# A change to a kernel

A Trainium2 kernel in Tile. Each change is traced through the code before it is run; then its result is given, and at the end why.

## The inputs

From the reference program:

~~~python
D_MODEL = 1024
BATCH = 1
SEQ = 1024
DEPTH = 1
N_MEM = 256
Q_BLOCK = 128
RMS_EPS = 1e-6
NEG_INF = -1e30
ROPE_THETA = 10000.0
POS_OFFSET_MAX = 1024
DIFF_HEADS = 8
DIFF_HALF_DIM = 32
DIFF_V_DIM = 2 * DIFF_HALF_DIM
DIFF_QK_WIDTH = DIFF_HEADS * 2 * DIFF_HALF_DIM
DIFF_WIDTH = DIFF_HEADS * DIFF_V_DIM
MLA_HEADS = 8
MLA_Q_RANK = 256
MLA_KV_RANK = 128
MLA_NOPE_DIM = 64
MLA_ROPE_DIM = 32
MLA_QK_DIM = MLA_NOPE_DIM + MLA_ROPE_DIM
MLA_V_DIM = 64
MLA_WIDTH = MLA_HEADS * MLA_V_DIM
MIX_WIDTH = DIFF_WIDTH + MLA_WIDTH
IN_SPLITS = (DIFF_QK_WIDTH,
             2 * DIFF_QK_WIDTH,
             2 * DIFF_QK_WIDTH + DIFF_WIDTH,
             2 * DIFF_QK_WIDTH + DIFF_WIDTH + MLA_Q_RANK,
             2 * DIFF_QK_WIDTH + DIFF_WIDTH + MLA_Q_RANK + MLA_KV_RANK)
IN_PROJ_WIDTH = IN_SPLITS[-1] + MLA_ROPE_DIM
MEM_HEADS = 4
MEM_HEAD_DIM = 128
MEM_WIDTH = MEM_HEADS * MEM_HEAD_DIM
N_GROUPS = 4
EXPERTS_PER_GROUP = 8
N_EXPERTS = N_GROUPS * EXPERTS_PER_GROUP
def setup_inputs(seed=0):
    out = dict(first_inputs(seed))
    for name, value in second_inputs(seed + 1).items():
        if name != "x":
            out[name + "_2"] = value
    return out
def setup_inputs(seed=0):
    import zlib
    import numpy as np
    out = dict(_drawn_inputs(seed))
    spreads = {}
    factors = {'diff_lambda_k2': 7.369,
     'norm_cross_g': 5.804,
     'norm_mem_g': 4.333,
     'b_group_router': 11.488,
     'b_expert_router': 3.342,
     'fox_q_gain_2': 7.179,
     'fox_k_gain_2': 8.0,
     'mlstm_i_bias_2': 200.0,
     'mlstm_h_gain_2': 4.057,
     'swa_q_gain_2': 8.0,
     'swa_k_gain_2': 8.0,
     'swa_sinks_2': 200.0,
     'rel_bias_2': 3.206}
    for name, (base, spread) in spreads.items():
        noise = np.random.default_rng([zlib.crc32(name.encode()), seed]).standard_normal(out[name].shape)
        drawn = base * np.exp(spread * noise) if base else spread * noise
        out[name] = jnp.asarray(drawn.astype(out[name].dtype))
    for name, factor in factors.items():
        out[name] = (out[name] * factor).astype(out[name].dtype)
    return out
~~~

## The kernel

This version passes the check below. Parts that the changes do not touch are left out, as marked.

~~~python
import math
from fractions import Fraction
from contextlib import ExitStack
import numpy as np
import concourse.bass as bass
import concourse.tile as tile
from concourse import mybir
from concourse._compat import with_exitstack
F32 = mybir.dt.float32
F32R = mybir.dt.float32r
I32 = mybir.dt.int32
U32 = mybir.dt.uint32
AF = mybir.ActivationFunctionType
OP = mybir.AluOpType
# ... lines 15 to 17 left out
P = 128
S = 1024
# ... lines 20 to 33 left out
def _gain_cols():
    col = 0
    for name, width in (
        ("norm_mix_g", 8), ("norm_cross_g", 8), ("norm_mem_g", 8), ("norm_ffn_g", 8),
# ... lines 38 to 46 left out
class K:
    def __init__(self, ctx, tc, a, out):
# ... lines 49 to 52 left out
        self.cp = ep(tc.tile_pool(name="cp", bufs=1))
        self.wp = ep(tc.tile_pool(name="wp", bufs=2))
        self.dp = ep(tc.tile_pool(name="dram", bufs=1, space=DRAM))
        self.pp = ep(tc.tile_pool(name="pp", bufs=2, space=PSUM))
# ... lines 57 to 60 left out
    def t(self, pool, shape, dt=F32, tag=None, bufs=None):
        return pool.tile(shape, dt, name=self.nm(tag), tag=tag, bufs=bufs)
    def ps(self, tag="mm", shape=(P, 512), bufs=None):
        return self.pp.tile(list(shape), F32, name=self.nm(tag), tag=tag, bufs=2)
    def hi(self, out, x):
        self.nc.scalar.copy(out, x)
    def lo(self, out, x, h, eng=None):
        (eng or self.nc.vector).tensor_tensor(out, x, h.bitcast(F32), op=OP.subtract)
    def load_w(self, src, kc, f):
        nc = self.nc
        out = []
        for c0 in range(0, kc, 4):
            n = min(4, kc - c0)
            raw = self.t(self.wp, [P, 4, P], tag="wraw", bufs=3)[:, :n, :f]
            nc.sync.dma_start(raw, src[c0 * P:(c0 + n) * P, :].rearrange("(c p) f -> p c f", p=P))
            h = self.t(self.wp, [P, 4, P], F32R, tag="whi", bufs=4)[:, :n, :f]
            self.hi(h, raw)
            l = self.t(self.wp, [P, 4, P], F32R, tag="wlo", bufs=4)[:, :n, :f]
            self.lo(l, raw, h, nc.gpsimd)
            out += [(h[:, i], l[:, i]) for i in range(n)]
        return out
    def mm3(self, out, pairs):
        n = len(pairs)
        for i, ((lh, ll), (rh, rl)) in enumerate(pairs):
            self.nc.tensor.matmul(out, lh, rh, start=(i == 0), stop=False)
            self.nc.tensor.matmul(out, lh, rl, start=False, stop=False)
            self.nc.tensor.matmul(out, ll, rh, start=False, stop=(i == n - 1))
    def consts(self):
# ... lines 89 to 95 left out
        for name, src, m in (("identr", "ident", 1.0), ("nmaskr", "cmask", -1.0), ("nonesr", "ones", -1.0)):
            c[name] = self.t(cp, [P, P], F32R, tag=name)
            nc.vector.tensor_scalar(c[name], c[src], m, None, op0=OP.mult)
# ... lines 99 to 101 left out
    def rstd(self, pool, ss, scale, extra=1.0, eps=EPS, den=None):
# ... lines 103 to 105 left out
        if den is None:
            V.tensor_scalar(v, ss, scale, eps, op0=OP.mult, op1=OP.add)
        else:
            V.scalar_tensor_tensor(t, den, eps, den, op0=OP.mult, op1=OP.mult)
# ... lines 110 to 119 left out
        ps = self.ps(tag)[:, :nb * k]
# ... lines 121 to 125 left out
        ps = self.ps(tag)[:, :n * P]
# ... lines 127 to 129 left out
    def norm_part(self, pool, xs, gain, t0, w, hh, hl, half=512, sqb=3, tag="T"):
        nc = self.nc
        nch = len(xs)
        sl = slice(t0, t0 + w)
        acc = None
        for c in range(nch):
            sq = self.t(pool, [P, half], tag="sq", bufs=sqb)[:, :w]
            nc.scalar.activation(sq, xs[c][:, sl], AF.Square)
            if acc is not None:
                nc.vector.tensor_tensor(sq, sq, acc, op=OP.add)
            acc = sq
        r = self.rows(self.rstd(pool, self.sums(acc, self.c["ones"][:, 0:1], tag), 1.0 / (nch * P)), tag)
        for c in range(nch):
            if hl is None:
                nc.vector.scalar_tensor_tensor(hh[c][:, sl], xs[c][:, sl], self.g(gain, c), r, op0=OP.mult, op1=OP.mult)
                continue
            y = self.t(pool, [P, half], tag="ny", bufs=2)[:, :w]
            nc.vector.scalar_tensor_tensor(y, xs[c][:, sl], self.g(gain, c), r, op0=OP.mult, op1=OP.mult)
            self.hi(hh[c][:, sl], y)
            self.lo(hl[c][:, sl], y, hh[c][:, sl], nc.gpsimd if c % 2 else nc.vector)
    def proj_t(self, w, hh, hl, m, ntok, sink):
        kc = len(hh)
        for t0 in range(0, ntok, 512):
            n = min(512, ntok - t0)
            ps = self.ps()[:m, :n]
            self.mm3(ps, [(w[c], (hh[c][:, t0:t0 + n], hl[c][:, t0:t0 + n])) for c in range(kc)])
            sink(ps, t0, n)
    def split_scaled(self, th, tl, x, c):
        c = float(np.float32(c))
        self.nc.scalar.activation(th, x, AF.Copy, scale=c)
        self.nc.vector.scalar_tensor_tensor(tl, x, c, th.bitcast(F32), op0=OP.mult, op1=OP.subtract)
    def split_sink(self, th, tl):
        def f(ps, t0, n):
            self.hi(th[:, t0:t0 + n], ps)
            self.lo(tl[:, t0:t0 + n], ps, th[:, t0:t0 + n])
        return f
    def first(self):
# ... lines 167 to 169 left out
        self.mix = [self.dp.tile([P, S], F32, name=f"mix{j}") for j in range(4)]
# ... lines 171 to 173 left out
        with ExitStack() as aes:
# ... lines 175 to 177 left out
            with tc.tile_pool(name="xp1", bufs=2) as xp:
                for t0 in range(0, S, 512):
                    xs = []
                    for c in range(8):
                        x = self.t(xp, [P, 512], tag=f"x{c}", bufs=2)
                        nc.sync.dma_start(x, a["xT"][c * P:(c + 1) * P, t0:t0 + 512])
                        xs.append(x)
                    self.norm_part(xp, xs, "norm_mix_g", 0, 512, *([y[:, t0:t0 + 512] for y in z] for z in (hh, hl)))
            sp = des.enter_context(tc.tile_pool(name="dsp", bufs=1, side="right"))
            ap = aes.enter_context(tc.tile_pool(name="dap", bufs=2))
# ... lines 188 to 204 left out
            with tc.tile_pool(name="mlad", bufs=1, side="right") as mp:
                self.mark("mlapre")
                self.mla_proj(mp)
# ... lines 208 to 210 left out
            self.xs = [self.x[:, c] for c in range(8)]
# ... lines 212 to 222 left out
            tp = mes.enter_context(tc.tile_pool(name="outt", bufs=1, side="right"))
            self.mark("wout2")
            mn = [self.mla_norm(tp, mo, 0)]
        with tc.tile_pool(name="outn", bufs=1) as np_:
# ... lines 227 to 236 left out
        pqi = self.t(pool, [P, NB], I32, tag="pqi", bufs=1)
        nc.sync.dma_start(pqi, a["positions"].rearrange("o (b p) -> p (o b)", p=P))
        npq = self.t(pool, [P, NB], tag="npq", bufs=1)
        nc.vector.tensor_copy(npq, pqi)
        nc.vector.tensor_scalar(npq, npq, -1.0, None, op0=OP.mult)
        return posk, npq
    def mla_norm(self, tp, mo, t0, pool=None):
        mh, ml = ([self.t(pool or tp, [P, 512], F32R, tag=f"{n}{c}", bufs=1) for c in range(4)] for n in ("mlh", "mll"))
        self.norm_part(tp, [m[:, t0:t0 + 512] for m in mo], "mla_out_g", 0, 512, mh, ml, sqb=2)
        return mh, ml
# ... lines 247 to 266 stand in the diff
            w = self.load_w(a["w_out"][512:1024, c * P:(c + 1) * P], 4, P)
            ps = self.ps()
            self.mm3(ps, [(w[i], (mn[0][i], mn[1][i])) for i in range(4)])
            nc.vector.tensor_tensor(self.xs[c][:, t0:t0 + 512], ps, self.xs[c][:, t0:t0 + 512], op=OP.add)
    def lam_const(self):
        nc, cp = self.nc, self.cp
        col, _ = GAINS["lam"]
        g = self.c["gains"]
        pr = self.t(cp, [32, 2], tag="lampr")
        nc.vector.tensor_tensor(pr[:, 0:1], g[0:32, col:col + 1], g[0:32, col + 1:col + 2], op=OP.mult)
        nc.vector.tensor_tensor(pr[:, 1:2], g[0:32, col + 2:col + 3], g[0:32, col + 3:col + 4], op=OP.mult)
        ps = self.ps()[:, :2]
        nc.tensor.matmul(ps, self.c["ones"][0:32, :], pr, start=True, stop=True)
# ... lines 280 to 282 left out
        nc.vector.scalar_tensor_tensor(lam, e[:, 1:2], 0.6 - 0.8, e[:, 0:1], op0=OP.add, op1=OP.subtract)
        return lam
    def latents(self, hh, hl, sp):
        nc, a = self.nc, self.a
        for f0, f in ((0, P), (P, P), (2 * P, P), (3 * P, 64)):
            w = self.load_w(a["w_lat"][:, f0:f0 + f], 8, f)
            def sink(ps, t0, n):
                y = self.t(sp, [P, 512], tag="lat", bufs=1)
                nc.scalar.copy(y[:f, :n], ps)
                nc.sync.dma_start(self.lat[f0:f0 + f, t0:t0 + n], y[:f, :n])
            self.proj_t(w, hh, hl, f, S, sink)
# ... lines 294 to 307 stand in the diff
                        self.split_scaled(th[r], tl[r], ps[r], -(32 ** -0.5) * 2.0 ** (2 * j + h + 1))
                else:
                    self.hi(th, ps)
                    self.lo(tl, ps, th)
                for r, src in enumerate((th, tl, th, tl) if nmq == "q" else (th, th, tl, tl)):
# ... lines 313 to 320 stand in the diff
        posk, npq = pos
        qd, kd, vd = d
        opair = self.t(sp, [P, S], tag="opair", bufs=1)
        den = self.row_sums(sp)
        for h in range(2):
            slope = 2.0 ** -(2 * j + h + 1)
            stk = []
            for m in range(2):
                for n, x in (("q", qd), ("k", kd)):
                    s = self.t(sp, [P, S], F32R, tag=f"s{n}{m}", bufs=2)
                    nc.sync.dma_start(s.bitcast(F32), x[2 * h + m])
                    stk.append(s)
            vs = self.head_values(sp, vd, h)
            for g in range(4):
                pth, ptl = self.pt_chunks(sp, 2 * g + 2)
                for i in range(2):
                    qb = 2 * g + i
                    nk = (qb + 1) * P
                    dist = self.t(sp, [P, S], tag="dist", bufs=2)
                    nc.scalar.activation(dist[:, :nk], posk[:, :nk], AF.Abs, bias=npq[:, qb:qb + 1])
                    nc.gpsimd.tensor_tensor(dist[:, qb * P:nk], dist[:, qb * P:nk], self.c["cmask"], op=OP.add)
                    st = self.t(sp, [P, 4], tag="st", bufs=6)
                    pr = []
                    for m in range(2):
                        sps = self.ps("S", (P, S), 2)
                        for k0 in range(0, nk, 512):
                            kn = min(512, nk - k0)
                            nc.tensor.matmul(sps[:, k0:k0 + kn], stk[2 * m][:, qb * P:(qb + 1) * P], stk[2 * m + 1][:, k0:k0 + kn], start=True, stop=True)
                        p = self.t(sp, [P, S], tag="p", bufs=4)
                        V.tensor_tensor_reduce(p[:, :nk], sps[:, :nk], dist[:, :nk], slope, 3e38, OP.add, OP.min, st[:, m:m + 1])
                        nc.scalar.activation(p[:, :nk], p[:, :nk], AF.Exp, scale=-1.0, bias=st[:, m:m + 1], accum_out=(den[:, qb, h:h + 1], st[:, 2:3])[m])
                        pr.append(p)
# ... lines 353 to 359 stand in the diff
            self.pv(*late)
        self.head_norm(opair, "diff_out_g", sp, 1.0 - 0.2, den.rearrange("p b h -> p (b h)"), tags=("p", 4))
        nc.sync.dma_start(self.mix[j], opair)
    def rope_tables(self, pool, tp):
        nc, a, V = self.nc, self.a, self.nc.vector
        pi = self.t(tp, [P, NB], I32, tag="ra")
        nc.sync.dma_start(pi, a["positions"].rearrange("o (b p) -> p (o b)", p=P))
        pf = self.t(tp, [P, NB], tag="rf")
        V.tensor_copy(pf, pi)
        fr = self.t(tp, [P, 32], tag="rfr")
# ... lines 370 to 380 left out
        for i, c in enumerate(TWO_PI):
# ... lines 382 to 394 left out
        for name, x in (("cos", n), ("sin", ang)):
# ... lines 396 to 398 left out
            for q in range(2):
# ... lines 400 to 402 left out
                nc.scalar.copy(y[:, q * 512:(q + 1) * 512], ps)
            out.append(y)
        return out
    def mla_proj(self, tp):
# ... lines 407 to 415 left out
        for t0 in range(0, S, 512):
            self.norm_part(tp, lat[2:], "mla_kv_norm_g", t0, 512, [ckh], [ckl], sqb=2, tag="mm")
            self.norm_part(tp, lat[:2], "mla_q_norm_g", t0, 512, cqh, cql, sqb=2, tag="mm")
        def to_dram(dst, rows, th, tl):
            for i, x in enumerate((th, tl)):
                nc.sync.dma_start(dst[i], x[rows].bitcast(F32))
        def pair(w, sh, sl, dst, j, scale):
            th, tl = (self.t(tp, [P, S], F32R, tag=n) for n in ("mth", "mtl"))
            def sink(ps, t0, n):
                self.split_scaled(th[:, t0:t0 + n], tl[:, t0:t0 + n], ps, scale)
            self.proj_t(w, sh, sl, P, S, sink if scale != 1.0 else self.split_sink(th, tl))
            to_dram(dst[:, 2 * j:2 * j + 2, 0:64], slice(0, P), th, tl)
        def keys(j):
            pair(self.load_w(a["w_ukv"][:, j * P:(j + 1) * P], 1, P), [ckh], [ckl], self.mk, j, 1.0)
        def queries(j):
            pair(self.load_w(a["w_uq"][:, j * P:(j + 1) * P], 2, P), cqh, cql, self.mq, j, sc)
        wv = self.load_wide(a["w_ukv"][:, 512:1024])
        for tt in range(NB):
# ... lines 434 to 440 stand in the diff
            nc.sync.dma_start(self.mv[:, tt], vs.rearrange("p h a d -> p h (a d)").bitcast(F32))
        cos, sin = self.rope_tables(tp, tp)
        kp, ks = (self.t(tp, [32, S], tag=f"lat{i}") for i in range(2))
        nc.sync.dma_start(kp, self.lat[384:416, :])
        nc.sync.dma_start(ks, self.lat[416:448, :])
        V.tensor_tensor(kp, kp, cos[0:32], op=OP.mult)
        V.tensor_tensor(ks, ks, sin[0:32], op=OP.mult)
        V.tensor_tensor(kp, kp, ks, op=OP.add)
        th, tl = (self.t(tp, [P, S], F32R, tag=n) for n in ("mth", "mtl"))
        self.hi(th[0:32], kp)
        self.lo(tl[0:32], kp, th[0:32])
        for n in range(8):
            to_dram(self.mk[:, n, 64:96], slice(0, 32), th, tl)
        for g in range(2):
            w0 = self.load_w(a["w_uq"][:, 512 + g * P:512 + (g + 1) * P], 2, P)
            w1 = self.load_w(a["w_uq"][:, 768 + g * P:768 + (g + 1) * P], 2, P)
            y = self.t(tp, [P, S], tag="qpy")
            self.proj_t(w0, cqh, cql, P, S, lambda ps, t0, n: V.tensor_tensor(y[:, t0:t0 + n], ps, cos[:, t0:t0 + n], op=OP.mult))
            def sink(ps, t0, n):
                z = self.t(tp, [P, 512], tag="qpz")
                V.tensor_tensor(z, ps, sin[:, t0:t0 + n], op=OP.mult)
                V.tensor_tensor(y[:, t0:t0 + n], y[:, t0:t0 + n], z, op=OP.add)
            self.proj_t(w1, cqh, cql, P, S, sink)
            th, tl = (self.t(tp, [P, S], F32R, tag=n) for n in ("mth", "mtl"))
            self.split_scaled(th, tl, y, sc)
            to_dram(self.mq[:, 4 * g:4 * g + 4, 64:96], slice(0, P), th, tl)
# ... lines 467 to 469 left out
    def mla_pair(self, sp, j, dst):
        nc, c, V = self.nc, self.c, self.nc.vector
        den = self.row_sums(sp)
        for h in range(2):
# ... lines 474 to 478 left out
                    nc.sync.dma_start(s.bitcast(F32), x[i, n])
                    stk.append(s)
            qh, ql, kh, kl = stk
            vs = self.head_values(sp, self.mv, n)
            def scores(sps, qb, k0, kn):
                q = slice(qb * P, qb * P + P)
                last = k0 + kn == (qb + 1) * P
                o = sps[:, k0:k0 + kn]
                nc.tensor.matmul(o, qh[:, q], kh[:, k0:k0 + kn], start=True, stop=False)
                nc.tensor.matmul(o, qh[:, q], kl[:, k0:k0 + kn], start=False, stop=False)
# ... lines 489 to 495 stand in the diff
        self.ck = self.dp.tile([2, 4, P, 256], F32, name="ckd")
        self.cv = self.dp.tile([2, 2, P, 512], F32, name="cvd")
        with tc.tile_pool(name="memp", bufs=1, side="right") as mp:
            mh, ml = ([self.t(mp, [P, 256], F32R, tag=f"{n}{c}") for c in range(8)] for n in ("mh", "ml"))
            ms = []
            for c in range(8):
# ... lines 502 to 514 stand in the diff
            pv = [self.ps(), self.ps()]
            for c in range(8):
                wh, wl = self.load_wide(a["w_mem_kv"][c * P:(c + 1) * P, 512:1024])
                for i in range(2):
                    sl = slice(i * P, i * P + P)
                    for n, (l, r) in enumerate(((mh[c], wh), (mh[c], wl), (ml[c], wh))):
                        nc.tensor.matmul(pv[i], l[:, sl], r, start=(c == 0 and n == 0), stop=(c == 7 and n == 2))
            for i in range(2):
                store(self.cv[:, i], pv[i], 512)
    def cross(self):
        self.mark("crossq")
        nc, tc, a, c = self.nc, self.tc, self.a, self.c
        with ExitStack() as es:
            cp = es.enter_context(tc.tile_pool(name="crp", bufs=1))
            kh, kl = ([self.t(cp, [P, 256], F32R, tag=f"{n}{h}") for h in range(4)] for n in ("ckh", "ckl"))
            vh, vl = ([self.t(cp, [P, 512], F32R, tag=f"{n}{h}") for h in range(2)] for n in ("cvh", "cvl"))
            for src, parts in ((self.ck, (kh, kl)), (self.cv, (vh, vl))):
                for i in range(2):
                    for h, x in enumerate(parts[i]):
                        nc.sync.dma_start(x.bitcast(F32), src[i, h])
            q = {}
            with tc.tile_pool(name="chp", bufs=1, side="right") as hp:
                for t0 in range(0, S, 512):
                    hh, hl = ([self.t(hp, [P, 512], F32R, tag=f"{n}{i}", bufs=1) for i in range(8)] for n in ("hh", "hl"))
                    self.norm_part(hp, [x[:, t0:t0 + 512] for x in self.xs], "norm_cross_g", 0, 512, hh, hl)
                    qh, ql = q[t0] = [[self.t(cp, [P, 512], F32R, tag=f"{n}{t0}{h}") for h in range(4)] for n in ("cqh", "cql")]
                    for h in range(4):
                        w = self.load_w(a["w_mem_q"][:, h * P:(h + 1) * P], 8, P)
                        self.proj_t(w, hh, hl, P, 512, lambda ps, _, n: self.split_scaled(qh[h], ql[h], ps, P ** -0.5))
            sp = es.enter_context(tc.tile_pool(name="csp", bufs=2))
            for t0 in range(0, S, 512):
# ... lines 546 to 548 left out
                for g in range(2):
                    pth, ptl = self.pt_chunks(sp, 8, 4)
                    for i in range(2):
                        qs = slice((2 * g + i) * P, (2 * g + i + 1) * P)
                        sps = self.ps("S", (P, S), 2)
                        for h in range(4):
                            self.mm3(sps[:, h * 256:(h + 1) * 256], [((qh[h][:, qs], ql[h][:, qs]), (kh[h], kl[h]))])
# ... lines 556 to 558 left out
                        nc.vector.tensor_reduce(st[:, 0:4], sps.rearrange("p (h k) -> p h k", h=4), axis=AX.X, op=OP.max, negate=True)
                        for h in range(4):
                            sl = slice(h * 256, (h + 1) * 256)
                            nc.scalar.activation(p[:, sl], sps[:, sl], AF.Exp, bias=st[:, h:h + 1], accum_out=st[:, 4 + h:5 + h])
                        nc.vector.reciprocal(st[:, 8:12], st[:, 4:8])
                        nc.gpsimd.tensor_tensor(p4, p4, st[:, 8:12, None].to_broadcast([P, 4, 256]), op=OP.mult)
                        self.transp(p, S, pth, ptl, i * P)
                    for h in range(4):
                        o = self.ps("T")[:, :256]
                        for kb in range(2):
                            v = slice(h * P, h * P + P)
                            i = 2 * h + kb
                            for n, (l, r) in enumerate(((vh[kb], pth), (vl[kb], pth), (vh[kb], ptl))):
                                nc.tensor.matmul(o, l[:, v], r[i // 4][:, i % 4], start=(kb == 0 and n == 0), stop=(kb == 1 and n == 2))
                        qs = slice(g * 256, (g + 1) * 256)
                        self.hi(oh[h][:, qs], o)
                        self.lo(ol[h][:, qs], o, oh[h][:, qs])
                self.mark("wmemo")
                for i in range(8):
                    w = self.load_w(a["w_mem_o"][:, i * P:(i + 1) * P], 4, P)
                    ps = self.ps()
                    self.mm3(ps, [(w[h], (oh[h], ol[h])) for h in range(4)])
                    nc.vector.tensor_tensor(self.xs[i][:, t0:t0 + 512], ps, self.xs[i][:, t0:t0 + 512], op=OP.add)
# ... lines 582 to 604 left out
    def route(self, pool, rp, lg):
# ... lines 606 to 619 left out
        den = self.t(rp, [P, NB, 1], tag="den")
        V.tensor_tensor(den, pk[0], pk[1], op=OP.add)
        V.reciprocal(den, den)
        wt = self.t(rp, [P, NB, 2], tag="wt")
        wm = self.t(pool, [P, NB, 2], tag="wm")
        for k in range(2):
            V.tensor_tensor(wt[:, :, k:k + 1], pk[k], den, op=OP.mult)
            V.tensor_tensor(wt[:, :, k:k + 1], wt[:, :, k:k + 1], gg, op=OP.mult)
        of = [self.t(rp, [P, NB, 4, 8], tag=f"of{k}") for k in range(2)]
# ... lines 629 to 638 left out
        off = self.t(rp, [P, NB + 1, 32], tag="off")
        V.memset(off[:, 0], 0.0)
        t3 = tot.rearrange("p (t e) -> p t e", e=32)
        for t in range(NB):
            V.tensor_tensor(off[:, t + 1], off[:, t], t3[:, t], op=OP.add)
        pos = self.t(rp, [P, NB, 32], tag="pos")
        V.tensor_tensor(pos, pin.rearrange("p (t e) -> p t e", e=32), off[:, 0:NB], op=OP.add)
        nov = self.t(rp, [P, 32, 7], tag="nov7")
        m7 = c["m128"]
        V.tensor_tensor(nov, off[:, NB, :, None].to_broadcast([P, 32, 7]), m7[:, None, :].to_broadcast([P, 32, 7]), op=OP.is_gt)
# ... lines 649 to 706 left out
    def expert(self, ep, idx, wgu, wd, hrow):
# ... lines 708 to 722 left out
        tp = self.ps("T")
# ... lines 724 to 726 left out
        nc.scalar.copy(ht.rearrange("p c t -> p (c t)"), tp[:, :256])
        y = self.t(ep, [P, D], tag="y", bufs=2)
        yp = self.ps("S", (P, S), 2)
# ... lines 730 to 732 left out
        nc.scalar.copy(y, yp)
        return y
    def moe(self):
# ... lines 736 to 740 left out
        with ExitStack() as es:
            wpool = es.enter_context(tc.tile_pool(name="moew", bufs=3))
            with tc.tile_pool(name="moeh", bufs=1) as hp:
                hf = [self.t(hp, [P, S], tag=f"hf{i}") for i in range(8)]
                for t0 in range(0, S, 512):
                    self.norm_part(hp, self.xs, "norm_ffn_g", t0, 512, hf, None)
# ... lines 747 to 762 left out
                for tt in range(NB):
                    row = self.t(hp, [P, D], tag="row", bufs=2)
                    for q in range(2):
# ... lines 766 to 768 left out
                        nc.scalar.copy(row[:, q * 512:(q + 1) * 512], tp)
# ... lines 770 to 785 left out
            with tc.For_i(0, n, 1) as ob:
# ... lines 787 to 800 left out
                for i in range(8):
                    for t0 in range(0, S, 512):
                        ps = self.ps()
                        nc.tensor.matmul(ps, y[:, i * P:(i + 1) * P], it[:, t0:t0 + 512], start=True, stop=True)
                        nc.vector.tensor_tensor(self.xs[i][:, t0:t0 + 512], ps, self.xs[i][:, t0:t0 + 512], op=OP.add)
    def combine_norm(self, tp, hh, hl):
# ... lines 807 to 815 left out
        for t0 in range(0, S, 512):
# ... lines 817 to 849 left out
            V.scalar_tensor_tensor(t, sb[:, :, 0], EPS, sb[:, :, 1], op0=OP.mult, op1=OP.add)
            r = self.rows(self.rstd(tp, t, 1.0 / D, eps=EPS * EPS), "T")
            sl = slice(t0, t0 + 512)
            for n in range(8):
                y = self.t(tp, [P, 512], tag="ny", bufs=3)
                V.scalar_tensor_tensor(y, self.xs[n][:, sl], g12[:, n:n + 1], r, op0=OP.mult, op1=OP.mult)
                self.hi(hh[n][:, sl], y)
                self.lo(hl[n][:, sl], y, hh[n][:, sl], nc.gpsimd if n % 2 else V)
        for t0, s1 in zip((0, 512), first):
            r = self.rows(self.rstd(tp, s1, 1.0 / D), "T")
            for n in range(8):
# ... lines 861 to 867 stand in the diff
                qb = 2 * g + i
                nk = (qb + 1) * P
# ... lines 870 to 876 stand in the diff
        self.pv(*late)
    def pt_chunks(self, sp, nkb, bufs=3):
        n = (nkb + 3) // 4
        return tuple([self.t(sp, [P, 4, 256], F32R, tag=tag, bufs=bufs) for _ in range(n)] for tag in ("pth", "ptl"))
    def load_wide(self, src):
        nc = self.nc
        f = src.shape[1]
        raw = self.t(self.wp, [P, 512], tag="wraw", bufs=3)[:, :f]
        nc.sync.dma_start(raw, src)
        h = self.t(self.wp, [P, 512], F32R, tag="whi", bufs=4)[:, :f]
        self.hi(h, raw)
# ... lines 888 to 894 stand in the diff
            kn = min(4, nkb - k0)
            tp = self.ps("T")
            for i in range(kn):
# ... lines 898 to 905 stand in the diff
        for pt in (pth, ptl):
            for kb in range(nkb):
                q0 = P if kb == nkb - 1 else 0
                nc.tensor.matmul(o[:, q0:256], vs[:, kb], pt[kb // 4][:, kb % 4, q0:256], start=(pt is pth and kb == 0), stop=(pt is ptl and kb == nkb - 1))
        tmp = self.t(pool, [64, 256], tag="otmp", bufs=1)
        nc.scalar.copy(tmp, o[64:128, :256])
        nc.vector.tensor_tensor(dst, o[0:64, :256], tmp, op=OP.add)
    def head_rows(self, y, r, tag):
        self.nc.vector.tensor_copy(y.rearrange("p (b d) -> p b d", d=64), r[:, :, None].to_broadcast([P, 2 * NB, 64]))
        yield
        for t0 in range(0, S, 512):
# ... lines 917 to 919 left out
            yield slice(t0, t0 + 512), ps
    def head_scale(self, pool, opair, den, tags):
        r = self.t(pool, [P, 2 * NB], tag="hsr", bufs=2)
        self.nc.vector.reciprocal(r, den)
        rows = self.head_rows(self.t(pool, [P, S], tag=tags[0], bufs=tags[1]), r, "T")
        next(rows)
        for sl, ps in rows:
            self.nc.vector.tensor_tensor(opair[:, sl], opair[:, sl], ps, op=OP.mult)
    def head_norm(self, opair, gain, pool, extra, den, gi=0, tags=("hsq", 1)):
        for _ in self.norm_steps(opair, gain, pool, extra, den, gi, "T", tags):
            pass
    def norm_steps(self, y, gain, pool, extra, den=None, gi=0, tag="mm", tags=("hsq", 1)):
# ... lines 932 to 934 left out
        r = self.rstd(pool, self.sums(sq, self.c["halves"], tag), 1.0 / 64, extra, den=den)
        rows = self.head_rows(sq, r, tag)
        yield next(rows)
        for sl, ps in rows:
            nc.vector.scalar_tensor_tensor(y[:, sl], y[:, sl], self.g(gain, gi), ps, op0=OP.mult, op1=OP.mult)
# ... lines 940 to 942 left out
    def w2(self, name, j, f=P):
        o = self.OFF[name] + j * P
        return self.load_w(self.a["w_in_2"][:, o:o + f], 8, f)
    def second_mix(self):
# ... lines 947 to 951 left out
        with ExitStack() as es:
# ... lines 953 to 956 left out
            with tc.tile_pool(name="h2t", bufs=2) as tp:
# ... lines 958 to 976 left out
            def three(n, j, gains):
                v = self.value_steps(self.w2(n + "v", j), hh, hl, sp, ("qkh", 2, 512))
                q, k = (self.qk_steps(n + x, j, hh, hl, sp, gains and gains[i], c) for i, (x, c) in enumerate((("q", 0.125), ("k", 1.0))))
                next(v)
                next(q)
                vd = next(v)
                next(k)
                if gains:
                    next(q)
                gates(1)
                qd = next(q)
                gates(1)
                return qd, paced(k), vd
# ... lines 990 to 1009 left out
            vd = self.value_steps(self.w2("sv", 0), hh, hl, sp, ("qkh", 2, 512))
            next(vd)
            kd = self.qk_steps("sk", 0, hh, hl, sp, "swa_k_gain_2", 1.0)
            next(kd)
            vd = next(vd)
# ... lines 1015 to 1018 left out
            sink = self.swa_sinks(ap)
            for j in range(4):
# ... lines 1021 to 1024 left out
                if j % 2 == 0:
                    ks = self.head_keys(ap, kd, j // 2)
                    vs = self.head_values(ap, vd, j // 2)
                self.swa(ap, j, qd[j], ks, vs, bd, sink)
# ... lines 1029 to 1036 left out
    def value_steps(self, w, hh, hl, sp, tag):
        nc = self.nc
        d = self.dp.tile([P, NB, 2, P], F32, name=self.nm("vd"))
        vt = []
        def sink(ps, t0, n):
            vt.append(self.t(sp, [P, tag[2]], tag=tag[0], bufs=tag[1])[:, :n])
            nc.scalar.copy(vt[-1], ps)
        self.proj_t(w, hh, hl, P, S, sink)
        yield
        for t0, v in zip(range(0, S, 512), vt):
            vs = self.t(sp, [P, 4, 2, 2, 64], F32R, tag="vs", bufs=1)
            tp = self.ps()
            for i in range(4):
                nc.tensor.transpose(tp[:, i * P:(i + 1) * P], v[:, i * P:(i + 1) * P], self.c["ident"])
            tv = tp.rearrange("p (i h d) -> p i h d", i=4, h=2)
            for h in range(2):
                dst = vs[:, :, h]
                self.hi(dst[:, :, 0], tv[:, :, h])
                self.lo(dst[:, :, 1], tv[:, :, h], dst[:, :, 0])
            nc.sync.dma_start(d[:, t0 // P:t0 // P + 4].rearrange("p t h e -> p (t h e)"), vs.rearrange("p t h a e -> p (t h a e)").bitcast(F32))
        yield d
    def head_values(self, pool, vd, h):
        vs = self.t(pool, [P, NB, P], F32R, tag="hvs", bufs=2)
        self.nc.sync.dma_start(vs.bitcast(F32), vd[:, :, h])
        return vs
    def qk_steps(self, name, j, hh, hl, sp, gain, scale):
        nc = self.nc
        f = self.t(sp, [P, S], tag="qkf", bufs=2)
        self.proj_t(self.w2(name, j), hh, hl, P, S, lambda ps, t0, n: nc.scalar.copy(f[:, t0:t0 + n], ps))
# ... lines 1066 to 1070 left out
        for t0 in range(0, S, 512):
            th, tl = (self.t(sp, [P, 512], F32R, tag=t, bufs=2) for t in ("qkh", "qkl"))
            x = f[:, t0:t0 + 512]
            if scale == 1.0:
                self.hi(th, x)
                self.lo(tl, x, th)
            else:
                self.split_scaled(th, tl, x, scale)
            nc.sync.dma_start(d[0, :, t0:t0 + 512], th.bitcast(F32))
            nc.sync.dma_start(d[1, :, t0:t0 + 512], tl.bitcast(F32))
        yield d
    def head_stack(self, pool, d, h, parts, tag):
        s = self.t(pool, [P, S], F32R, tag=tag, bufs=2)
        for i, p in enumerate(parts):
# ... lines 1085 to 1088 left out
    def stack_scores(self, o, q, ks, k0, kn, last=True):
        self.nc.tensor.matmul(o, q, ks[0][:, k0:k0 + kn], start=True, stop=False)
        self.nc.tensor.matmul(o, q[0:64], ks[1][0:64, k0:k0 + kn], start=False, stop=last)
    def row_bcast(self, dst, cols):
        nc = self.nc
        for q in range(2):
# ... lines 1095 to 1099 left out
            nc.scalar.copy(dst[:, q * 512:(q + 1) * 512], ps)
    def small_cols(self, hh, hl, qp, sp):
        nc, a, c = self.nc, self.a, self.c
        V = nc.vector
        w = self.load_w(a["w_small"], 8, 12)
# ... lines 1105 to 1107 left out
        self.proj_t(w, hh, hl, 12, S, lambda ps, t0, n: nc.scalar.activation(zt[:, t0:t0 + n], ps, AF.Identity, bias=bs))
# ... lines 1109 to 1127 left out
    def running_sums(self, qp, ls):
# ... lines 1129 to 1135 left out
        off = self.t(qp, [P, NB + 1, 12], tag="csoff", bufs=1)
        V.memset(off[:, 0], 0.0)
        t3 = tot.rearrange("p (t e) -> p t e", e=12)
        for t in range(NB):
            V.tensor_tensor(off[:, t + 1], off[:, t], t3[:, t], op=OP.add)
        cs = self.t(qp, [P, NB, 12], tag="cs", bufs=1)
        V.tensor_tensor(cs, pin.rearrange("p (t e) -> p t e", e=12), off[:, 0:NB], op=OP.add)
        return cs
    def fox_decay(self, ap, sp, cs):
# ... lines 1145 to 1151 left out
        self.hi(ck, cb)
        self.lo(cl, cb, ck)
# ... lines 1154 to 1156 left out
    def fox(self, sp, j, d, ck):
        nc, c = self.nc, self.c
        qd, kd, vd = d
        opair = self.t(sp, [P, S], tag="opair", bufs=1)
        den = self.row_sums(sp)
        for h in range(2):
            n = 2 * j + h
            r = slice(32 * n, 32 * n + 32)
            qs, ks = self.head_stack(sp, qd, h, (0, 1), "hq"), self.head_keys(sp, kd, h)
            vs = self.head_values(sp, vd, h)
            def scores(sps, qb, k0, kn):
                last = k0 + kn == (qb + 1) * P
                o = sps[:, k0:k0 + kn]
                self.stack_scores(o, qs[:, qb * P:(qb + 1) * P], ks, k0, kn, last=False)
                nc.tensor.matmul(o, c["nonesr"][r], ck[r, k0:k0 + kn], start=False, stop=not last)
                if last:
                    nc.tensor.matmul(sps[:, qb * P:k0 + kn], c["identr"], c["nmaskr"], start=False, stop=True)
            self.attend(sp, scores, lambda sps, qb, nk: self.softmax_rows(sp, sps, nk, den[:, qb, h:h + 1], 3), vs, opair[64 * h:64 * h + 64])
        self.head_scale(sp, opair, den.rearrange("p b h -> p (b h)"), ("p", 3))
        nc.sync.dma_start(self.yd[j * P:(j + 1) * P, :], opair)
    def softmax_rows(self, sp, sps, nk, den, bufs):
        nc = self.nc
        st = self.t(sp, [P, 4], tag="st", bufs=6)
        p = self.t(sp, [P, S], tag="p", bufs=bufs)
        nc.vector.tensor_reduce(st[:, 0:1], sps[:, :nk], axis=AX.X, op=OP.max, negate=True)
        nc.scalar.activation(p[:, :nk], sps[:, :nk], AF.Exp, bias=st[:, 0:1], accum_out=den)
        return p
# ... lines 1184 to 1187 left out
    def out_gate(self, j, hh, hl, sp):
        nc, V = self.nc, self.nc.vector
        def sink(ps, t0, n):
            t = self.t(sp, [P, 512], tag="gate", bufs=2)
            nc.scalar.activation(t[:, :n], ps, AF.Exp, scale=-1.0)
            V.tensor_scalar(t[:, :n], t[:, :n], 1.0, None, op0=OP.add)
            V.reciprocal(t[:, :n], t[:, :n])
            nc.sync.dma_start(self.md[j * P:(j + 1) * P, t0:t0 + n], t[:, :n])
        self.proj_t(self.w2("mo", j), hh, hl, P, S, sink)
    def mlstm(self, sp, j, d, cols, cs):
        nc, c = self.nc, self.c
        V = nc.vector
        qd, kd, vd = d
        gg, gmx, floor = cols
        opair = self.t(sp, [P, S], tag="opair", bufs=1)
        den = self.row_sums(sp)
        for h in range(2):
            n = 2 * j + h
            qs, ks = self.head_stack(sp, qd, h, (0, 1), "hq"), self.head_keys(sp, kd, h)
            vs = self.head_values(sp, vd, h)
# ... lines 1208 to 1214 left out
            def scores(sps, qb, k0, kn):
                self.stack_scores(sps[:, k0:k0 + kn], qs[:, qb * P:(qb + 1) * P], ks, k0, kn)
            def probs(sps, qb, nk):
                gd = self.t(sp, [P, P], tag="gd", bufs=2)
                ng = gmx[:, qb, n:n + 1]
                fl = floor[:, qb, n:n + 1]
                V.tensor_tensor_reduce(gd, gb[:, nk - P:nk], c["nmask"], 1.0, bm[:, qb:qb + 1], OP.add, OP.max, ng)
                V.tensor_tensor(fl, ng, cs[:, qb, 8 + n:9 + n], op=OP.add)
                nc.scalar.activation(fl, fl, AF.Exp, scale=-1.0)
                V.tensor_scalar(ng, ng, -1.0, None, op0=OP.mult)
                st = self.t(sp, [P, 4], tag="st", bufs=6)
                p = self.t(sp, [P, S], tag="p", bufs=3)
                if qb:
                    nc.scalar.activation(p[:, :nk - P], gb[:, :nk - P], AF.Exp, bias=ng)
                nc.scalar.activation(p[:, nk - P:nk], gd, AF.Exp, bias=ng)
                V.tensor_tensor_reduce(p[:, :nk], sps[:, :nk], p[:, :nk], 1.0, 0.0, OP.mult, OP.add, st[:, 0:1])
                V.scalar_tensor_tensor(st[:, 1:2], st[:, 0:1], -1.0, st[:, 0:1], op0=OP.mult, op1=OP.max)
                V.tensor_tensor(den[:, qb, h:h + 1], st[:, 1:2], fl, op=OP.max)
                return p
# ... lines 1234 to 1262 left out
    def swa(self, sp, j, qd, ks, vs, bd, sinks):
# ... lines 1264 to 1267 left out
        den = self.row_sums(sp)
        for h in range(2):
# ... lines 1270 to 1273 left out
            for g in range(2):
                pth, ptl = (self.t(sp, [P, 4, 256], F32R, tag=t, bufs=3).rearrange("p k (x q) -> p (k x) q", q=P) for t in ("pth", "ptl"))
                i0 = 7 * g
                sps = self.ps("S", (P, S), 2)
# ... lines 1278 to 1280 left out
                for i in range(4):
                    qb = 4 * g + i
                    k0 = max(0, qb - 1) * P
                    nk = (qb + 1) * P - k0
# ... lines 1285 to 1291 left out
                for i in range(0, 4, 2):
# ... lines 1293 to 1300 left out
                    src = tp[:, :m * P].rearrange("p (k q) -> p k q", q=P)
# ... lines 1302 to 1306 left out
    def band_pv(self, vs, pth, ptl, q0, i0, dst, pool):
# ... lines 1308 to 1310 left out
        for i, b in enumerate(order):
            lo, hi = max(b, q0), min(b + 2, q0 + 4)
            cols, src = slice((lo - q0) * P, (hi - q0) * P), slice(lo + b - i0, hi + b - i0)
# ... lines 1314 to 1318 left out
    def conv(self, hh, hl, sp):
        nc = self.nc
        V = nc.vector
        for j in range(2):
# ... lines 1323 to 1326 left out
            def sink(ps, t0, n):
                V.tensor_tensor(z[:, 2 + t0:2 + t0 + n], ps, z[:, 2 + t0:2 + t0 + n], op=OP.mult)
# ... lines 1329 to 1336 left out
    def gate_halves(self, units, hh, hl, sp, halves=(0, 512)):
# ... lines 1338 to 1348 left out
    def merge(self):
# ... lines 1350 to 1352 left out
        self.xs = [self.x[:, i] for i in range(8)]
        tes, mes, yes = ExitStack(), ExitStack(), ExitStack()
        tp = tes.enter_context(tc.tile_pool(name="fft", bufs=1, side="right"))
        mp = mes.enter_context(tc.tile_pool(name="mgp", bufs=1, side="right"))
# ... lines 1357 to 1362 left out
        def gated(t0):
            hs = slice(t0, t0 + 512)
            yh, yl = ([self.t(yp, [P, 512], F32R, tag=f"{n}{i}") for i in range(10)] for n in ("yh", "yl"))
            mh, ml = ([self.t(mp, [P, 512], F32R, tag=f"{n}{i}") for i in range(8)] for n in ("mh", "ml"))
# ... lines 1367 to 1396 left out
        sp = yes.enter_context(tc.tile_pool(name="mys", bufs=1))
# ... lines 1398 to 1407 left out
        sp = ep(tc.tile_pool(name="ffs", bufs=2))
# ... lines 1409 to 1423 left out
    def ff_in(self, sp, f0, n, act, fh, halves):
        nc, a = self.nc, self.a
        for i in range(n):
# ... lines 1427 to 1435 left out
            for t0 in halves:
                sl = slice(t0, t0 + 512)
# ... lines 1438 to 1443 left out
    def ff_out(self, f0, n, act, out=None):
        nc = self.nc
        for i in range(8):
            w = self.load_w(self.a["w_down_2"][f0 * P:(f0 + n) * P, i * P:(i + 1) * P], n, P)
            def sink(ps, t0, m):
                sl = slice(t0, t0 + m)
                nc.vector.tensor_tensor(self.xs[i][:, sl], ps, self.xs[i][:, sl], op=OP.add)
                if out is not None:
                    nc.sync.dma_start(out[i * P:(i + 1) * P, sl], self.xs[i][:, sl])
# ... lines 1453 to 1538 left out
~~~

## The check

Each version is built for the chip and then run in the instruction-level simulator with its race detector on. The run must end, and the outputs must be finite and agree with the reference within bounds. A version can fail by a data race, a semaphore race, a deadlock, NaN or inf, wrong values, a read of memory that it has not written, or a refusal by the build. The simulator fills memory that was never written with NaN and refuses most reads of bytes that still belong to an earlier tile. Tile gives a tile its slot at its first write; tiles of one tag take their slots in the order in which the code first writes them, while other ready work may be reordered; a deadlock over slots is found when the kernel is built.

## Change 1, to the kernel above

~~~diff
--- before.py
+++ after.py
@@ -247,20 +247,21 @@
     def out_first(self):
         nc, tc, a = self.nc, self.tc, self.a
         with tc.tile_pool(name="mxp", bufs=1, side="right") as mp:
-            mh, ml = ([self.t(mp, [P, S], F32R, tag=f"{n}{c}") for c in range(4)] for n in ("mh", "ml"))
-            for c in range(4):
-                for t0 in range(0, S, 512):
-                    sl = slice(t0, t0 + 512)
-                    y = self.t(mp, [P, 512], tag="my", bufs=1)
-                    nc.sync.dma_start(y, self.mix[c][:, sl])
-                    self.hi(mh[c][:, sl], y)
-                    self.lo(ml[c][:, sl], y, mh[c][:, sl], nc.gpsimd)
             for c in range(8):
                 nc.sync.dma_start(self.xs[c], a["xT"][c * P:(c + 1) * P, :])
-                w = self.load_w(a["w_out"][0:512, c * P:(c + 1) * P], 4, P)
-                def sink(ps, t0, n):
-                    nc.vector.tensor_tensor(self.xs[c][:, t0:t0 + n], ps, self.xs[c][:, t0:t0 + n], op=OP.add)
-                self.proj_t(w, mh, ml, P, S, sink)
+            for t0 in range(0, S, 512):
+                sl = slice(t0, t0 + 512)
+                mh, ml = ([self.t(mp, [P, 512], F32R, tag=f"{n}{c}") for c in range(4)] for n in ("mh", "ml"))
+                for c in range(4):
+                    y = self.t(mp, [P, 512], tag="my", bufs=2)
+                    nc.sync.dma_start(y, self.mix[c][:, sl])
+                    self.hi(mh[c], y)
+                    self.lo(ml[c], y, mh[c], nc.gpsimd)
+                for c in range(8):
+                    w = self.load_w(a["w_out"][0:512, c * P:(c + 1) * P], 4, P)
+                    ps = self.ps()
+                    self.mm3(ps, [(w[i], (mh[i], ml[i])) for i in range(4)])
+                    nc.vector.tensor_tensor(self.xs[c][:, sl], ps, self.xs[c][:, sl], op=OP.add)
     def out_second(self, mn, t0):
         nc, a = self.nc, self.a
         for c in range(8):
@@ -294,14 +295,15 @@
     def diff_proj(self, j, hh, hl, sp):
         nc, a = self.nc, self.a
         w = self.load_w(a["w_in"][:, 1024 + j * P:1024 + (j + 1) * P], 8, P)
-        v = self.value_steps(w, hh, hl, sp, ("qkh", 3, 512))
+        v = self.value_steps(w, hh, hl, sp, ("qkh", 2, 512))
         next(v)
+        vd = next(v)
         out = []
         for nmq, off in (("q", 0), ("k", 512)):
             w = self.load_w(a["w_in"][:, off + j * P:off + (j + 1) * P], 8, P)
             d = self.dp.tile([4, P, S], F32, name=self.nm("ds"))
             def sink(ps, t0, n):
-                th, tl = (self.t(sp, [P, 512], F32R, tag=t, bufs=3) for t in ("qkh", "qkl"))
+                th, tl = (self.t(sp, [P, 512], F32R, tag=t, bufs=2) for t in ("qkh", "qkl"))
                 if nmq == "q":
                     for h in range(2):
                         r = slice(64 * h, 64 * h + 64)
@@ -313,8 +315,6 @@
                     nc.sync.dma_start(d[:, 32 * r:32 * r + 32, t0:t0 + n], src.bitcast(F32))
             self.proj_t(w, hh, hl, P, S, sink)
             out.append(d)
-            if nmq == "q":
-                vd = next(v)
         return out + [vd]
     def diff_pair(self, sp, j, d, pos, lam):
         nc, V = self.nc, self.nc.vector
@@ -353,7 +353,7 @@
                     V.reciprocal(st[:, 3:4], st[:, 2:3])
                     V.scalar_tensor_tensor(st[:, 3:4], st[:, 3:4], den[:, qb, h:h + 1], lam, op0=OP.mult, op1=OP.mult)
                     V.scalar_tensor_tensor(pr[0][:, :nk], pr[1][:, :nk], st[:, 3:4], pr[0][:, :nk], op0=OP.mult, op1=OP.add)
-                    self.transp(pr[0], nk, pth, ptl, i * P)
+                    self.transp(pr[0], nk, pth, ptl, i * P, sp)
                     if i == 0 and g:
                         self.pv(*late)
                 late = vs, pth, ptl, 2 * g + 2, opair[64 * h:64 * h + 64, g * 256:(g + 1) * 256], sp
@@ -434,7 +434,7 @@
             ps = self.ps()
             sl = slice(tt * P, tt * P + P)
             self.mm3(ps, [((ckh[:, sl], ckl[:, sl]), wv)])
-            vs = self.t(tp, [P, 8, 2, 64], F32R, tag="mvs", bufs=2)
+            vs = self.t(tp, [P, 8, 2, 64], F32R, tag="mvs", bufs=1)
             src = ps.rearrange("p (h d) -> p h d", d=64)
             self.hi(vs[:, :, 0], src)
             self.lo(vs[:, :, 1], src, vs[:, :, 0])
@@ -489,7 +489,7 @@
                 nc.tensor.matmul(o, ql[:, q], kh[:, k0:k0 + kn], start=False, stop=not last)
                 if last:
                     nc.tensor.matmul(sps[:, qb * P:k0 + kn], c["identr"], c["nmaskr"], start=False, stop=True)
-            self.attend(sp, scores, lambda sps, qb, nk: self.softmax_rows(sp, sps, nk, den[:, qb, h:h + 1], 4), vs, dst[64 * h:64 * h + 64])
+            self.attend(sp, scores, lambda sps, qb, nk: self.softmax_rows(sp, sps, nk, den[:, qb, h:h + 1], 4), vs, dst[64 * h:64 * h + 64], sp)
         self.head_scale(sp, dst, den.rearrange("p b h -> p (b h)"), ("p", 4))
     def mem_kv(self):
         nc, tc, a = self.nc, self.tc, self.a
@@ -502,13 +502,15 @@
                 m = self.t(mp, [P, 256], tag=f"m{c}")
                 nc.sync.dma_start(m, a["memT"][c * P:(c + 1) * P, :])
                 ms.append(m)
-            self.norm_part(mp, ms, "norm_mem_g", 0, 256, mh, ml, half=256, tag="mm")
+            self.norm_part(mp, ms, "norm_mem_g", 0, 256, mh, ml, half=256, sqb=2, tag="mm")
             def store(dst, ps, n):
-                th, tl = (self.t(mp, [P, 512], F32R, tag=t)[:, :n] for t in ("cth", "ctl"))
-                self.hi(th, ps)
-                self.lo(tl, ps, th)
-                for i, x in enumerate((th, tl)):
-                    nc.sync.dma_start(dst[i], x.bitcast(F32))
+                for n0 in range(0, n, 256):
+                    sl = slice(n0, n0 + 256)
+                    th, tl = (self.t(mp, [P, 256], F32R, tag=t) for t in ("cth", "ctl"))
+                    self.hi(th, ps[:, sl])
+                    self.lo(tl, ps[:, sl], th)
+                    for i, x in enumerate((th, tl)):
+                        nc.sync.dma_start(dst[i, :, sl], x.bitcast(F32))
             for h in range(4):
                 w = self.load_w(a["w_mem_kv"][:, h * P:(h + 1) * P], 8, P)
                 self.proj_t(w, mh, ml, P, 256, lambda ps, t0, n: store(self.ck[:, h], ps, n))
@@ -861,7 +863,7 @@
                 y = self.t(tp, [P, 512], tag="xd", bufs=3)
                 V.scalar_tensor_tensor(y, self.xs[n][:, t0:t0 + 512], self.g("norm_final_g", n), r, op0=OP.mult, op1=OP.mult)
                 nc.sync.dma_start(self.xd[n * P:(n + 1) * P, t0:t0 + 512], y)
-    def attend(self, sp, scores, probs, vs, dst):
+    def attend(self, sp, scores, probs, vs, dst, raw=None):
         for g in range(4):
             pth, ptl = self.pt_chunks(sp, 2 * g + 2)
             for i in range(2):
@@ -870,7 +872,7 @@
                 sps = self.ps("S", (P, S), 2)
                 for k0 in range(0, nk, 512):
                     scores(sps, qb, k0, min(512, nk - k0))
-                self.transp(probs(sps, qb, nk), nk, pth, ptl, i * P)
+                self.transp(probs(sps, qb, nk), nk, pth, ptl, i * P, raw)
                 if i == 0 and g:
                     self.pv(*late)
             late = vs, pth, ptl, 2 * g + 2, dst[:, g * 256:(g + 1) * 256], sp
@@ -888,7 +890,7 @@
         l = self.t(self.wp, [P, 512], F32R, tag="wlo", bufs=4)[:, :f]
         self.lo(l, raw, h, nc.gpsimd)
         return h, l
-    def transp(self, p, nk, pth, ptl, off):
+    def transp(self, p, nk, pth, ptl, off, raw=None):
         nc = self.nc
         nkb = nk // P
         for k0 in range(0, nkb, 4):
@@ -898,8 +900,14 @@
                 nc.tensor.transpose(tp[:, i * P:(i + 1) * P], p[:, (k0 + i) * P:(k0 + i + 1) * P], self.c["ident"])
             src = tp[:, :kn * P].rearrange("p (k q) -> p k q", q=P)
             h, l = (x[k0 // 4][:, :kn, off:off + P] for x in (pth, ptl))
-            self.hi(h, src)
-            self.lo(l, src, h)
+            if not raw:
+                self.hi(h, src)
+                self.lo(l, src, h)
+                continue
+            y = self.t(raw, [P, 4, P], tag="praw", bufs=2)[:, :kn]
+            nc.scalar.copy(y, src)
+            nc.vector.tensor_copy(h, y)
+            self.lo(l, y, h, nc.gpsimd)
     def pv(self, vs, pth, ptl, nkb, dst, pool):
         nc = self.nc
         o = self.ps("T")
~~~

### Trace

1. The hunks in order.
   - `out_first`: the residual loads into `self.xs[c]` move to a loop of their own. The tags `mh{c}`/`ml{c}` shrink from `[P, S]` to `[P, 512]` and are allocated once per `t0`. The tag `my` goes from 1 to 2 buffers. `proj_t` becomes an inline `self.ps()` plus `mm3`, and the weights load twice.
   - `diff_proj`: tags `qkh`/`qkl` go from 3 to 2 buffers, and the second `next(v)` moves directly after the first.
   - `diff_pair`: `transp` receives `sp`.
   - `mla_proj`: `mvs` goes from 2 buffers to 1.
   - `mla_pair`: `attend` receives `sp`.
   - `mem_kv`: `sqb=2`, and `store` works in 256-column pieces.
   - `attend` and `transp`: optional `raw`, a new tag `praw` `[P, 4, P]` F32 with 2 buffers, and a path through SBUF with the subtraction on GpSimd.

2. `out_first`, shapes. At `t0`=0, `mh[c]` is `[P,512]`; `self.hi(mh[c], y)` and `self.lo(ml[c], y, mh[c], nc.gpsimd)` cover all 512 columns. `mm3` takes `w[i]` as a `[P,P]` pair and `(mh[i], ml[i])` as `[P,512]`, with output `self.ps()` `[P,512]`, one 2 KiB bank. The starts are (0, first) and the stop is at i=3, third matmul: 12 matmuls in one group. The add targets `self.xs[c][:, sl]`, 512 columns. `out_second` has the same form of weights and operands. The shapes agree.

3. Do the one-buffer tags `mh0`..`ml3` deadlock at the second trip? The first write for `t0`=512 needs a release of the `t0`=0 tile, whose last readers are the matmuls of c=7 in the first trip. These need `w` (tags `wraw` 3, `whi` 4, `wlo` 4) and `ps` (`mm` 2). One `load_w(...,4,P)` takes one tile of each weight tag, so nothing in trip 0 waits on trip 1. Weight loads of trip 1 are written after the trip-1 activations. The `my` tiles rotate in two slots: c=2 waits for the readers of c=0, a ScalarE copy and a GpSimd subtract. No cycle is found.

4. Who reads the residual? `nc.sync.dma_start(self.xs[c], ...)` writes the full S columns before both adds, and the second trip touches columns 512 to 1023, which the first did not. The old closure's order per c was the same DMA then adds. The space of `self.x` was already live before this hunk. `mxp` falls: mh/ml 8 x 4096 = 32768 bytes to 8 x 2048 = 16384, and `my` rises 2048. The net is 14336 bytes less per partition.

5. `diff_proj`: what do the three generator stops give? `value_steps` runs `proj_t`, then `yield`, then transposes, then `yield d`. `next(v)` returns None, and `vd = next(v)` returns `d`. `vd` now exists before the loop, and `return out + [vd]` has q, k, v in order, matching `qd, kd, vd = d`.

6. The tag `qkh` with two buffers. In `value_steps`, `proj_t` with S=1024 calls the sink twice, so `vt` holds two `[P,512]` tiles, slots 0 and 1, both live until their transposes. With the old order (the q projection between the stops) two buffers would have made the q sink's `th` wait for a tile whose readers were written later. Does the new order remove that? Yes: the transposes of both `v` tiles are written by `vd = next(v)` before the first `th`. The q sink's `th` at t0=0 takes slot 0 after the four transposes of the first tile; those need `tp = self.ps()`.
   PSUM `mm` has two slots, whose earlier users are the two v `proj_t` tiles, released by the copies into `vt`. `vs` has one buffer: trip two waits on the DMA out of trip one. `three` in the second half uses the same two-buffer declaration with `next(v)` first. No cycle.

7. The dtype under a tag: `vt` is F32 and `th` F32R, both 2048 bytes per partition. The passing code already shared the tag at 3 with both dtypes, and the size is equal on its face. The buffer count is 2 at every `qkh`/`qkl` use within this pool: `value_steps` through `tag[1]`=2, and the sink at 2. A `bufs` mismatch within a tag is absent. The `self.w2` load is not involved.

8. Weights held in `diff_proj`. `w = self.load_w(..., 8, P)` makes two tiles of each tag; `whi`/`wlo` have 4, so two sets may be live. As in the old order, the v weights are dead before the q weights. `wraw` 3 suffices, since each raw dies at its `lo`.

9. `mvs` with one buffer: `vs` is written by `hi` and `lo`, then the DMA to `self.mv[:, tt]` reads it. The next `tt` waits on that DMA. The `mm` PSUM tile of tt+1 may be filled meanwhile and waits for its evacuation; nothing in trip tt needs trip tt+1. The step closes at the DMA line.

10. `mem_kv` with `sqb=2`. In `norm_part`, `sq` of c is written by the Square, then rewritten in place with `acc`. At c=2, the new `sq` needs slot 0, whose tile's last reader is the add at c=1, already written. So two live tiles suffice: c=1's accumulated and c=2's new. After the loop `self.sums(acc, ...)` reads the last one. `mla_norm` calls it with `sqb=2` too. No cycle.

11. `store`, first use: `store(self.ck[:, h], ps, n)` with n=256. `self.ck` is `[2,4,P,256]`, so `dst` is `[2,P,256]`; `dst[i, :, sl]` is `[P,256]`. Second use: `store(self.cv[:, i], pv[i], 512)`, `dst` `[2,P,512]`, trips n0=0 and 256. `ps[:, sl]` on `self.ps()[:m,:n]` of 256 columns: `slice(0,256)` is in bounds. The inner loop's `i` is local to `store`, and the outer loop variable `i` belongs to `mem_kv`; `store` assigns its own, so `self.cv[:, i]` is unaffected. `sl` in `store` is local as well. Every column of `cv` is written: 256 + 256. Tags `cth`/`ctl` have one buffer by the pool's `bufs=1`; trip 256 waits for the DMA of trip 0. Reads in `cross` are `src[i, h]` of both tensors, fully written.

12. `transp` with `raw`. `if not raw` tests a pool object: for `sp` it is a `TilePool`. Whether that class defines a length or truth value is not shown; a plain object is true. If false, the old path runs, which is also correct. Either branch defines `h` and `l`.

13. The operands of the new branch. `y` is `[P,4,P]` cut to `[:, :kn]`, `src` is `[P,kn,P]` in PSUM; `nc.scalar.copy(y, src)` is a ScalarE read of PSUM, legal. `nc.vector.tensor_copy(h, y)` reads F32 SBUF and writes F32R SBUF, rounding as the `hi` copy does on ScalarE. Does VectorE round to F32R on output? `consts` uses `nc.vector.tensor_scalar(c[name], c[src], ...)` into F32R tiles, and every `lo` writes F32R by `nc.vector.tensor_tensor`, so an F32R VectorE output is in use. If `h` kept more bits than F32R, `y - h` would shrink with it; the Trainium skill does not say how float32r rounds. The remainder `l` is formed from `h.bitcast(F32)`, so h+l equals y whichever rounding is used.

14. `self.lo(l, y, h, nc.gpsimd)`: the operands are `l` in SBUF, `y` in `praw` in SBUF and `h` in SBUF. The skill's page "PSUM — Partial Sum Buffer" rules that GpSimd cannot touch PSUM; `src` would have been illegal, and `y` avoids it. `bitcast` on the sliced `h`, shape `[P,kn,P]`, is the same call as before. Subtract on `nc.gpsimd` with an F32R output already occurs in `load_w` with the same three kinds of operand.

15. Slots of `praw`. For nk=1024, nkb=8, trips k0=0 and 4 use both slots; the next `transp` waits on the first slot's readers, the VectorE copy and the GpSimd subtract. Do those need anything later? `h` and `l` lie in `pth`/`ptl` tiles, `bufs=3` each; `pt_chunks` takes n=(2g+2+3)//4 tiles: 1,1,2,2 for g=0..3. At g=3, i=0, `transp` precedes `self.pv(*late)` of g=2, with two chunks held by g=2 and two wanted by g=3, in three slots. Trip qb=6: nkb=7, k0=0 and 4 write both chunks of g=3 before `pv` of g=2 is written. The fourth live tile would have to wait for the g=2 `pv`.

16. Is step 15 a new deadlock? The slot for the second g=3 chunk frees once `pv` reads the first g=2 chunk for its last time. That `pv` is later in program order but on TensorE, which needs only `self.ps("T")` and data already written. With the old path, the blocked instruction was `hi` on ScalarE, then `lo` on VectorE. Now the blocked first writer is the VectorE `tensor_copy(h, y)`, while ScalarE can already do `nc.scalar.copy(y, src)`. `T` has two slots: with the new path the second `T` tile is released by the ScalarE copy, independent of `pth`. `pv` needs a `T` slot, then ends with a ScalarE `tmp` copy and a VectorE add. The slot freeing requires only `pv` matmuls; if the scheduler issues in ready order, `pv` may run ahead of the blocked write, since tags differ. The `T` tile of k0=4 formerly stayed held by the blocked copy, leaving the other `T` slot for `pv`; now both free. For `ptl`, the write by GpSimd likewise waits on the ptl half of the same `pv`, with the `praw` slot held. Nothing in `pv` uses `praw`. The wait closes without a cycle.

17. Space in the attention pools. `praw` adds 2 x 2048 = 4096 bytes in `sp` of `diff_pair` and of `mla_pair`. Credits: `qkh` and `qkl` each fall 2048 bytes, 4096 in total, if `diff_proj`'s `sp` is the same pool, and that call is in lines left out. For `mla_pair` the pool's other contents are also left out, so its total cannot be formed. The reductions in `mxp`, `mvs` (4096) and `memp` (`sq` 1024, `cth`/`ctl` 2048) look like room made for side-by-side pools.

18. Races: the added ScalarE, VectorE and GpSimd instructions pass data only through Tile tiles `y`, `h`, `l`, whose accesses Tile tracks. VectorE and GpSimd both read `y`, reads only, and GpSimd's `h` read follows the VectorE write across engines under Tile's semaphores. `ps` of `out_first` is released by the VectorE add.

19. The riskiest new access is the GpSimd subtract in `transp`, closed by `nc.scalar.copy(y, src)`, which moves its operand into SBUF first. The slot chain of steps 15 and 16 is relaxed, not tightened, by the earlier release of `T`. The remaining doubt is the unseen space total around `praw`, then a slot cycle. Forecast: the version passes.

Verdict before the run: it passes the check (chance of passing: 82 in 100).

### Result

The version passed the check.

## Why change 1 passed

A near version deadlocked:

~~~text
DeadlockException: Deadlock detected!
Tile qkh_118_448 (needed by I-450, InstActivation from kernel.py::159) is waiting for a slot of tag 'qkh' of pool 'dsp' (bufs=2); all of that tag's slots are held by qkh_107_381, qkh_109_408.
Tile dist_167_657 (needed by I-658, InstActivation from kernel.py::341) is waiting for a slot of tag 'dist' of pool 'dap' (bufs=2); all of that tag's slots are held by dist_149_608, dist_157_631.
Tile mm_124_494 (needed by I-495, InstMatmult from kernel.py::1059) is waiting for a slot of tag 'mm' of pool 'pp' (bufs=2); all of that tag's slots are held by mm_117_423, mm_120_458.
[cut]
~~~

From that version to this one:

~~~diff
--- before.py
+++ after.py
@@ -298,4 +298,5 @@
         v = self.value_steps(w, hh, hl, sp, ("qkh", 2, 512))
         next(v)
+        vd = next(v)
         out = []
         for nmq, off in (("q", 0), ("k", 512)):
@@ -315,6 +316,4 @@
             self.proj_t(w, hh, hl, P, S, sink)
             out.append(d)
-            if nmq == "q":
-                vd = next(v)
         return out + [vd]
     def diff_pair(self, sp, j, d, pos, lam):
~~~

The place most likely to break was `diff_proj`, where the tag `qkh` falls from 3 buffers to 2. `value_steps` fills both slots: its sink appends one `[P, 512]` tile per call, and `proj_t` calls it at t0=0 and t0=512. The transposes that read those tiles come only after the bare `yield`. The added `vd = next(v)`, directly after `next(v)`, writes those transposes before the first q-sink `th` asks for a slot, so both slots can be released.

The near version differs only in where that line stands: after the q projection, under `if nmq == "q":`. Its message says `qkh_118_448`, needed by a ScalarE activation, waits while `qkh_107_381` and `qkh_109_408` hold both slots; likely these are the first q `th` and the two v tiles. The transposes that would free them are written after both q-sink calls, and they need `mm` PSUM; `mm_124_494` is shown waiting on two held `mm` tiles, likely the q projection's, whose evacuation waits for `qkh`. That closes the cycle.

The deciding rule: by the check's description and the message, tiles of one tag take slots in the order in which the code first writes them, and a tile waits while all of its tag's slots are held; a held slot frees only after its tile's last access, here a read. With 3 buffers, the old order had a third slot for the first `th`.

On a chip. No chip run of this version is shown, and a pass in the simulator leaves that open.

The trace in hindsight. The forecast was right, and step 6 decided it, with step 5 for the generator's stops. Step 17's "`mvs` (4096)" is correct, 8 x 2 x 64 x 4 bytes. Step 16's "The slot freeing requires only `pv` matmuls" holds for the `pth` slots as far as `pv` goes; the GpSimd subtract that reads `h` must have finished too. Step 7's "The buffer count is 2 at every `qkh`/`qkl` use within this pool" agrees with the printed uses. Step 13 is false in two details. Not every `lo` runs on VectorE, since `load_w` passes `nc.gpsimd`; and `l` is itself an F32R tile, so "h+l equals y whichever rounding is used" does not follow. Step 5 speaks of three generator stops where `value_steps` has two. Neither touches the slot argument. Steps 12 and 17 rested on things not printed: the truth value of a `TilePool`, and the pools' remaining contents with the `sp` passed to `diff_proj`. The message puts `qkh` in pool `dsp` and `dist` of `diff_pair` in pool `dap`, so step 17's credit from `qkh` and `qkl` is not in the pool that takes `praw` there. The pass settles the space total and the slot chains; it does not show which branch of `transp` ran.

To carry over. When a tag shared by a paused generator and a later sink loses a buffer, check that the generator's readers of its tiles are written before the sink's first request for a slot.
